# A change to a kernel

A Trainium2 kernel in Tile. Each change is traced through the code before it is run; then its result is given, and at the end why.

## The inputs

From the reference program:

~~~python
D_MODEL = 1024
BATCH = 1
SEQ = 1024
DEPTH = 1
ATT_HEADS = 8
HEAD_DIM = 64
D_ATT = ATT_HEADS * HEAD_DIM
Q_BLOCK = 128
ATT_SCALE = HEAD_DIM ** -0.5
FORGET_BIAS_MEAN = 2.0
D_CONV = 256
CONV_WIDTH = 31
POOL_WINDOWS = (2, 4, 8, 16)
N_POOL = len(POOL_WINDOWS)
POOL_GROUP = 64
D_POOL = N_POOL * POOL_GROUP
D_MIX = D_ATT + D_CONV + D_POOL
D_IN = 3 * D_ATT + ATT_HEADS + 2 * D_CONV + D_POOL
D_FF = 2816
FFN_CONV_WIDTH = 3
EPS = 1e-6
NEG = -1e30
DA_HEADS = 4
DA_QK = DA_HEADS * 2 * HEAD_DIM
DA_V = DA_HEADS * 2 * HEAD_DIM
NA_HEADS = 8
NA_W = NA_HEADS * HEAD_DIM
GRID_W = 64
NA_ROWS = 8
NA_COLS = 16
D_FF_2 = int(math.ceil(8 * D_MODEL / 3 / 256) * 256)
IN_COLS = 2 * DA_QK + DA_V + 3 * NA_W + 2 * D_MODEL
NEG_2 = -1e30
_drawn_inputs = setup_inputs
def setup_inputs(seed=0):
    out = dict(first_inputs(seed))
    for name, value in second_inputs(seed + 1).items():
        if name != "x":
            out[name + "_2"] = value
    return out
def setup_inputs(seed=0):
    import zlib
    import numpy as np
    out = dict(_drawn_inputs(seed))
    spreads = {}
    factors = {'norm1_g': 2.802,
     'q_norm_g': 8.0,
     'k_norm_g': 8.0,
     'conv_ln_g': 12.213,
     'conv_ln_b': 11.513,
     'norm2_g': 3.092,
     'lambda_q1_2': 8.0,
     'subln_w_2': 23.155,
     'rpb_2': 25.915,
     'post_mix_w_2': 19.899,
     'pre_ffn_w_2': 13.922,
     'post_ffn_w_2': 27.422,
     'conv_dw_b': 4.28}
    for name, (base, spread) in spreads.items():
        noise = np.random.default_rng([zlib.crc32(name.encode()), seed]).standard_normal(out[name].shape)
        drawn = base * np.exp(spread * noise) if base else spread * noise
        out[name] = __import__('jax').numpy.asarray(drawn.astype(out[name].dtype))
    for name, factor in factors.items():
        out[name] = (out[name] * factor).astype(out[name].dtype)
    return out
~~~

## The kernel

This version passes the check below. Parts that the changes do not touch are left out, as marked.

~~~python
from contextlib import ExitStack
import numpy as np
import concourse.bass as bass
import concourse.tile as tile
from concourse import mybir
from concourse.masks import make_identity
F32 = mybir.dt.float32
F32R = mybir.dt.float32r
AF = mybir.ActivationFunctionType
ALU = mybir.AluOpType
AX = mybir.AxisListType
PSUM = bass.MemoryType.PSUM
DRAM = bass.MemoryType.DRAM
P = 128
S = 1024
D = 1024
NB = S // P
# ... lines 18 to 31 left out
CAUSAL = [(0, i + 1) for i in range(NB)]
NEIGH = [(0, 4), (0, 4), (0, 5), (1, 5), (2, 5), (3, 5), (4, 4), (4, 4)]
def shape_constants():
# ... lines 35 to 41 left out
    ok = np.repeat(np.tile(col_in[:, None, :], (1, 2, 1))[:, None], 12, axis=1)
# ... lines 43 to 53 left out
            inv[g * 64:(g + 1) * 64, j, 16] = 1.0 / w
    return {
        "c_alibi": np.ascontiguousarray(alibi, dtype=np.float32),
# ... lines 57 to 62 stand in the diff
        self.probe = probe or (lambda name, ap: None)
        self.stop = stop
        e = ctx.enter_context
        self.cpool = e(tc.tile_pool(name="consts", bufs=1))
        self.small = e(tc.tile_pool(name="small", bufs=6))
        self.dram = e(tc.tile_pool(name="dram", bufs=1, space=DRAM))
# ... lines 69 to 74 stand in the diff
            kw["space"] = space
        return self.tc.tile_pool(**kw)
    def bufs_of(self, tag):
        b = {"fa": 2, "up": 3}.get(tag)
        return {} if b is None else {"bufs": b}
    def n(self, base):
        self.uid += 1
        return f"{base}_{self.uid}"
    def sm(self, w=1, tag="st", bufs=None):
        return self.small.tile([P, w], F32, tag=f"{tag}{w}", name=self.n(tag), bufs=bufs)
    def mm(self, out, lhsT, rhs, start, stop):
        self.nc.tensor.matmul(out, lhsT, rhs, start=start, stop=stop)
    def mm3(self, out, lh, ll, rh, rl, start, stop):
        self.mm(out, lh, rh, start, False)
        self.mm(out, lh, rl, False, False)
        self.mm(out, ll, rh, False, stop)
# ... lines 91 to 96 left out
        raw = self.wpool.tile([P, 1024], F32, tag="wr", name=self.n("wr"), bufs=2)
# ... lines 98 to 103 left out
    def load_cols(self, W, col, nk=8, k0=0, w=P, **kw):
        n = nk * w
        hi, lo = self.load_w([(lambda r: r[:, :n].rearrange("p (k m) -> p k m", k=nk),
                               W[k0 * P:(k0 + nk) * P, col:col + w].rearrange("(k p) m -> p k m", p=P))],
                             n=n, **kw)
        return (hi.rearrange("p (k m) -> p k m", k=nk), lo.rearrange("p (k m) -> p k m", k=nk))
    def rsqrt(self, ms, scale, w=1):
# ... lines 111 to 117 left out
        t = self.cpool.tile([P, D], F32, tag="gB", name=self.n("gB"), bufs=1)
        self.nc.sync.dma_start(out=t, in_=vec.partition_broadcast(P))
        return t
    def new_hT(self):
        hi = [self.hpool.tile([P, 8, 512], F32R, tag="hTh", name=self.n("hTh")) for _ in range(2)]
        lo = [self.hpool.tile([P, 8, 512], F32R, tag="hTl", name=self.n("hTl")) for _ in range(2)]
        return hi, lo
    def norm_T(self, i, src, gB, hT, pool, ps, xtag="xs", ttag="tr"):
        nc = self.nc
        xs = pool.tile([P, D], F32, tag=xtag, name=self.n("xs"), **self.bufs_of(xtag))
        ms = self.sm(1, "ms")
        nc.scalar.activation(out=xs, in_=src, func=AF.Square, accum_out=ms)
        r = self.rsqrt(ms, 1.0 / D)
        nc.vector.scalar_tensor_tensor(out=xs, in0=src, scalar=r, in1=gB, op0=ALU.mult, op1=ALU.mult)
        hf, b4 = divmod(i, 4)
        for c4 in range(2):
            tr = ps.tile([P, 512], F32, tag=ttag, name=self.n("tr"), **self.bufs_of(ttag))
            for c in range(4):
                nc.tensor.transpose(tr[:, c * P:(c + 1) * P], xs[:, (c4 * 4 + c) * P:(c4 * 4 + c + 1) * P], self.ident)
            dst = (slice(None), slice(c4 * 4, c4 * 4 + 4), slice(b4 * P, b4 * P + P))
            tv = tr.rearrange("p (c t) -> p c t", c=4)
            nc.scalar.copy(out=hT[0][hf][dst], in_=tv)
            nc.vector.tensor_tensor(out=hT[1][hf][dst], in0=tv, in1=hT[0][hf][dst].bitcast(F32), op=ALU.subtract)
    def lin_b(self, ps, w, hT, half, nk=8, k0=0, m=P):
        hi, lo = w
        for k in range(nk):
            self.mm3(ps, hi[:, k, :m], lo[:, k, :m], hT[0][half][:, k0 + k, :], hT[1][half][:, k0 + k, :],
                     k == 0, k == nk - 1)
    def lin_a(self, ps, ws, hT, blk):
# ... lines 147 to 149 left out
        for hi, lo in ws:
            for j in range(hi.shape[1]):
                xh, xl = hT[0][hf][:, k, sl], hT[1][hf][:, k, sl]
                self.mm(ps, xh, hi[:, j, :], k == 0, False)
                self.mm(ps, xh, lo[:, j, :], False, False)
                self.mm(ps, xl, hi[:, j, :], False, k == 7)
                k += 1
    def consts(self):
        nc, I, c = self.nc, self.I, self.cpool
        self.ident = c.tile([P, P], F32, tag="ident", name="ident")
# ... lines 160 to 165 stand in the diff
        self.vT = c.tile([P, nrow], F32, tag="vT", name="vT")
# ... lines 167 to 173 stand in the diff
                nc.sync.dma_start(out=st[o:o + r, :], in_=I[name].rearrange("o (r p) -> (o r) p", p=P))
                self.vcol[name] = o
                o += r
            for name in ("q_norm_g", "k_norm_g"):
                for j in range(2):
# ... lines 179 to 185 stand in the diff
            nc.sync.dma_start(out=cd, in_=I["conv_dw_w"][0])
            for j in range(2):
                nc.tensor.transpose(tp[:, 64 + j * 32:64 + j * 32 + 31], cd[:, j * P:(j + 1) * P], self.ident[:31, :31])
            nc.vector.tensor_copy(self.dwT, tp[:, 64:128].rearrange("p (j t) -> p j t", j=2)[:, :, :31])
            fd = sp.tile([2 * NF, 3, P], F32, tag="fd", name="fd")
            nc.sync.dma_start(out=fd, in_=I["ffn_dw_w"][0].rearrange("j (c p) -> c j p", p=P))
            for j in range(3):
                nc.tensor.transpose(tp[:, 128 + j * 64:128 + j * 64 + 2 * NF], fd[:, j, :], self.ident[:2 * NF, :2 * NF])
            nc.vector.tensor_copy(self.fdw, tp[:, 128:320].rearrange("p (j c) -> p j c", j=3)[:, :, :2 * NF])
        q = self.vcol["q_norm_g"]
        nc.vector.tensor_scalar(out=self.vT[:, q:q + 1], in0=self.vT[:, q:q + 1], scalar1=-0.125, scalar2=None, op0=ALU.mult)
        s = self.vcol["subln_w_2"]
        li = 1.0 - (0.8 - 0.6)
        nc.vector.tensor_scalar(out=self.vT[:, s:s + 1], in0=self.vT[:, s:s + 1], scalar1=li, scalar2=None, op0=ALU.mult)
    def vec(self, name, j=0):
        o = self.vcol[name] + j
# ... lines 202 to 209 stand in the diff
        else:
            nc.scalar.activation(out=nh, in_=ps_tile, func=AF.Identity, scale=scale)
            nc.vector.scalar_tensor_tensor(out=nl, in0=ps_tile, scalar=scale, in1=nh.bitcast(F32),
                                           op0=ALU.mult, op1=ALU.subtract)
        cs = slice(half * 512, half * 512 + 512)
        nc.sync.dma_start(out=dst[0, :, cs], in_=nh.bitcast(F32))
        nc.sync.dma_start(out=dst[1, :, cs], in_=nl.bitcast(F32))
    def load_stacks(self, pool, qd, kd, lane, bufs=2):
        nc = self.nc
        out = []
        for tag, src in (("QS", (qd[0], qd[1])), ("KH", (kd[0], kd[0])), ("KL", (kd[1], kd[1]))):
            t = pool.tile([P, S], F32R, tag=tag, name=self.n(tag), bufs=bufs)
            for j in range(2):
                nc.sync.dma_start(out=t[j * 64:(j + 1) * 64, :].bitcast(F32), in_=src[j][lane:lane + 64, :])
            out.append(t)
        return out
    def score_rows(self, st, qb, kb0, nb, in1, t, ps):
        nc = self.nc
        QS, KH, KL = st
# ... lines 229 to 235 stand in the diff
            self.mm(sc[:, :nn], q, KL[:, k0:k0 + nn], False, True)
            for a, b, ap in in1(b0 * P, b0 * P + nn):
                m2 = self.sm(1, "mx")
                nc.vector.tensor_tensor_reduce(out=t[:, a:b], in0=sc[:, a - b0 * P:b - b0 * P], in1=ap,
                                               op0=ALU.add, op1=ALU.min, scale=1.0, scalar=m, accum_out=m2)
                m = m2
        s = self.sm(1, "sum")
        nc.scalar.activation(out=t[:, :nb * P], in_=t[:, :nb * P], func=AF.Exp, scale=-1.0, bias=m, accum_out=s)
        return s
# ... lines 245 to 256 stand in the diff
                    nc.gpsimd.tensor_scalar(out=t[:, :nb * P], in0=t[:, :nb * P], scalar1=r, scalar2=1.0,
                                            op0=ALU.mult, op1=ALU.mult)
                    ts[qb] = t
                q0 = 2 * j
                kbs = sorted({k for qb in ts for k in range(spans[qb][0], sum(spans[qb]))})
                pieces = []
                for kb in kbs:
                    qs = [qb for qb in (q0, q0 + 1) if spans[qb][0] <= kb < sum(spans[qb])]
# ... lines 265 to 267 left out
                for pc in pieces:
                    if used + len(pc[1]) > 4:
                        banks.append(cur)
                        cur, used = [], 0
                    cur.append(pc)
                    used += len(pc[1])
                banks.append(cur)
                first = True
                for bk in banks:
                    tr = ps.tile([P, 512], F32, tag="tr", name=self.n("tr"))
                    o = 0
                    for kb, qs in bk:
                        for qb in qs:
                            c = (kb - spans[qb][0]) * P
                            nc.tensor.transpose(tr[:, o * P:(o + 1) * P], ts[qb][:, c:c + P], self.ident)
# ... lines 283 to 286 left out
                    nc.scalar.copy(out=ph[:, :w], in_=tr[:, :w])
                    nc.vector.tensor_tensor(out=pl[:, :w], in0=tr[:, :w], in1=ph[:, :w].bitcast(F32), op=ALU.subtract)
                    o = 0
                    for kb, qs in bk:
                        c0 = (j % 2) * 256 + (qs[0] - q0) * P
                        n = len(qs) * P
                        last = (kb, qs) == pieces[-1]
                        self.mm(pv[:, c0:c0 + n], V[:, kb, :], ph[:, o * P:o * P + n], first, False)
                        self.mm(pv[:, c0:c0 + n], V[:, kb, :], pl[:, o * P:o * P + n], False, last)
# ... lines 296 to 305 stand in the diff
        nh = 256 // hd
        for b2 in range(4):
            pt = ps.tile([P, 512], F32, tag="mm", name=self.n("mm"))
            for b in range(2):
                self.lin_a(pt[:, b * 256:(b + 1) * 256], ws, hT, b2 * 2 + b)
            vs = pool.tile([P, 2 * nh, 2, hd], F32R, tag="vst", name=self.n("vst"), bufs=1)
            pv = pt.rearrange("p (g e) -> p g e", e=hd)
            nc.scalar.copy(out=vs[:, :, 0, :], in_=pv)
            nc.vector.tensor_tensor(out=vs[:, :, 1, :], in0=pv, in1=vs[:, :, 0, :].bitcast(F32), op=ALU.subtract)
            for h in range(nh):
# ... lines 316 to 321 stand in the diff
        dr = self.dram
        hT = self.new_hT()
        self.mixD = dr.tile([8, P, S], F32, tag="mixD", name="mixD")
        qD = dr.tile([4, 2, P, S], F32, tag="qD", name="qD")
        kD = dr.tile([4, 2, P, S], F32, tag="kD", name="kD")
        vD = dr.tile([8, P, NB, P], F32, tag="vD", name="vD")
# ... lines 328 to 352 stand in the diff
                        V = pb.tile([P, NB, P], F32R, tag="V", name=self.n("V"))
                        nc.sync.dma_start(out=V.bitcast(F32), in_=vD[h])
                        cB = pb.tile([P, S], F32, tag="cB", name=self.n("cB"))
                        nc.sync.dma_start(out=cB, in_=cumD[h].partition_broadcast(P))
                        cG = pb.tile([P, NB, P], F32, tag="cG", name=self.n("cG"))
# ... lines 358 to 360 left out
                        def in1(qb, cB=cB, cG=cG):
                            def f(a, b):
                                d = qb * P
                                r = []
                                if a < min(b, d):
                                    r.append((a, min(b, d), cB[:, a:min(b, d)]))
                                if b > d:
# ... lines 368 to 375 stand in the diff
        nc.sync.dma_start(out=raw, in_=W[:, 1536:1544].rearrange("(k p) m -> p k m", p=P))
        hi = pc.tile([P, 8, 8], F32R, tag="fgh", name="fgh")
        lo = pc.tile([P, 8, 8], F32R, tag="fgl", name="fgl")
        self.split(raw, hi, lo)
        bf = pc.tile([8, 1], F32, tag="bf", name="bf")
        nc.sync.dma_start(out=bf, in_=self.I["b_f"].rearrange("o h -> h o"))
        z = pc.tile([8, S], F32, tag="fz", name="fz")
        for h in range(2):
# ... lines 384 to 389 stand in the diff
        nc.scalar.activation(out=e, in_=a, func=AF.Exp, scale=-1.0)
        u = pc.tile([8, S], F32, tag="fu", name="fu")
        nc.vector.tensor_scalar(out=u, in0=e, scalar1=1.0, scalar2=None, op0=ALU.add)
        nc.scalar.activation(out=a, in_=u, func=AF.Ln)
        nc.vector.scalar_tensor_tensor(out=e, in0=u, scalar=-1.0, in1=e, op0=ALU.add, op1=ALU.subtract)
        nc.scalar.activation(out=u, in_=a, func=AF.Exp, scale=-1.0)
        nc.vector.tensor_tensor(out=e, in0=e, in1=u, op=ALU.mult)
        nc.vector.tensor_tensor(out=a, in0=a, in1=e, op=ALU.subtract)
        nc.vector.scalar_tensor_tensor(out=z, in0=z, scalar=0.0, in1=a, op0=ALU.min, op1=ALU.subtract)
# ... lines 399 to 428 stand in the diff
            for b2 in range(2):
                tr = ps.tile([P, 512], F32, tag="tr", name=self.n("tr"))
                for b in range(2):
                    for j in range(2):
                        c = h * 512 + (b2 * 2 + b) * P
                        nc.tensor.transpose(tr[:, (b * 2 + j) * P:(b * 2 + j + 1) * P], acc[j][:, c:c + P], self.ident)
                for b in range(2):
                    sl = tr[:, b * 256:(b + 1) * 256]
# ... lines 437 to 441 left out
                    nc.vector.tensor_scalar(out=xn[:, b2 * 2 + b, :], in0=sl, scalar1=mv[:, 0:1], scalar2=r,
                                            op0=ALU.subtract, op1=ALU.mult)
            hs = []
            for j in range(2):
                tr = ps.tile([P, 512], F32, tag="tr", name=self.n("tr"))
                for b in range(4):
                    nc.tensor.transpose(tr[:, b * P:(b + 1) * P], xn[:, b, j * P:(j + 1) * P], self.ident)
                s = pc.tile([P, 512], F32, tag=f"hs{j}", name=self.n("hs"))
                nc.scalar.activation(out=s, in_=tr, func=AF.Silu, scale=self.vec("conv_ln_g", j), bias=self.vec("conv_ln_b", j))
                hs.append(s)
            for m in range(2):
                pt = ps.tile([P, 512], F32, tag="mm", name=self.n("mm"))
                for j in range(2):
                    self.mm(pt, pw[:, j, m * P:(m + 1) * P], hs[j], j == 0, j == 1)
# ... lines 456 to 461 stand in the diff
        nc.sync.dma_start(out=inv, in_=I["c_pool_inv"].rearrange("p (j t) -> p j t", j=2))
        wp = pc.tile([P, 2, P], F32, tag="wp", name="wp")
        nc.vector.memset(wp, 0.0)
        for j in range(2):
            for g in range(2):
                nc.sync.dma_start(out=wp[g * 64:(g + 1) * 64, j, g * 64:(g + 1) * 64], in_=I["pool_w"][0, 2 * j + g])
        Z = 16
        for j in range(2):
            w = self.load_cols(W, 2056 + j * P)
            u = pc.tile([P, Z + S], F32, tag="pu", name=self.n("pu"))
            nc.vector.memset(u[:, 0:Z], 0.0)
            for h in range(2):
# ... lines 474 to 479 stand in the diff
                nx = pc.tile([P, Z + S], F32, tag=("ps0", "ps1")[i % 2], name=self.n("psm"))
                nc.vector.memset(nx[:, 0:Z], 0.0)
                pr = sums[width]
                nc.gpsimd.tensor_tensor(out=nx[:, Z:], in0=pr[:, Z:], in1=pr[:, Z - width:Z + S - width], op=ALU.add)
                width *= 2
                sums[width] = nx
            dd = pc.tile([P, S], F32, tag="pd", name=self.n("pd"))
            for g in range(2):
                sl = slice(g * 64, (g + 1) * 64)
                sw = sums[WINDOWS[2 * j + g]]
                nc.vector.tensor_tensor(out=dd[sl, 0:16], in0=sw[sl, Z:Z + 16], in1=inv[sl, j, 0:16], op=ALU.mult)
                nc.vector.tensor_tensor(out=dd[sl, 0:16], in0=dd[sl, 0:16], in1=u[sl, Z:Z + 16], op=ALU.subtract)
                nc.vector.scalar_tensor_tensor(out=dd[sl, 16:], in0=sw[sl, Z + 16:], scalar=inv[sl, j, 16:17],
                                               in1=u[sl, Z + 16:], op0=ALU.mult, op1=ALU.subtract)
            for h in range(2):
                pt = ps.tile([P, 512], F32, tag="mm", name=self.n("mm"))
                self.mm(pt, wp[:, j, :], dd[:, h * 512:(h + 1) * 512], True, True)
                o = pc.tile([P, 512], F32, tag="mo", name=self.n("mo"), bufs=2)
                nc.scalar.activation(out=o, in_=pt, func=AF.Identity, scale=self.vec("pool_scale", j))
                nc.sync.dma_start(out=self.mixD[6 + j][:, h * 512:(h + 1) * 512], in_=o)
    def qk_unit(self, W, pr, hT, ps, pa, qD, kD):
        nc = self.nc
        ws = []
        for i in range(2):
            rows = W[i * 512:(i + 1) * 512]
            parts = []
            for j in range(2):
                c = j * 512 + pr * P
                parts.append((lambda r, j=j: r.rearrange("p (k m) -> p k m", k=4)[:, :, j * P:(j + 1) * P],
                              rows[:, c:c + P].rearrange("(k p) m -> p k m", p=P)))
            hi, lo = self.load_w(parts)
            ws.append((hi.rearrange("p (k m) -> p k m", k=4), lo.rearrange("p (k m) -> p k m", k=4)))
        for half in range(2):
            qn = []
            for b2 in range(2):
# ... lines 515 to 535 stand in the diff
        nc.sync.dma_start(out=raw, in_=src)
        for h in range(2):
            self.split(raw[:, h * 512:(h + 1) * 512], hT[0][h][:, c, :], hT[1][h][:, c, :], nc.vector)
    def out1(self, xpool):
        nc, I = self.nc, self.I
        W = I["w_out"][0]
        mT = self.new_hT()
        for c in (4, 5, 6, 7, 0, 1, 2, 3):
            self.split_T(self.mixD[c], mT, c)
        ps = self.ps_mix
        self.x1 = []
        for i in range(NB):
            t = xpool.tile([P, D], F32, tag="x1", name=self.n("x1"), bufs=NB)
            nc.sync.dma_start(out=t, in_=I["x"][0, i * P:(i + 1) * P, :])
            self.x1.append(t)
        gB = self.bcast_row(I["norm2_g"][0])
        hT = None
        order = (4, 5, 6, 7, 0, 1, 2, 3)
        with self.pool("p2", 2) as pp:
            for dh in range(2):
                ws = []
                for k in order:
                    ws.append(self.load_w([(lambda r: r[:, :512], W[k * P:(k + 1) * P, dh * 512:(dh + 1) * 512])],
                                          n=512, pool=pp, th="woh", tl="wol", bufs=12))
                for i in range(NB):
                    hf, b4 = divmod(i, 4)
                    pt = ps.tile([P, 512], F32, tag="mm", name=self.n("mm"))
                    for n, k in enumerate(order):
                        sl = slice(b4 * P, b4 * P + P)
                        xh, xl = mT[0][hf][:, k, sl], mT[1][hf][:, k, sl]
                        self.mm(pt, xh, ws[n][0], n == 0, False)
                        self.mm(pt, xh, ws[n][1], False, False)
                        self.mm(pt, xl, ws[n][0], False, n == 7)
                    xs = self.x1[i][:, dh * 512:(dh + 1) * 512]
                    nc.vector.tensor_tensor(out=xs, in0=pt, in1=xs, op=ALU.add)
# ... lines 571 to 630 left out
    def qk_b(self, W, qc, kc, hT, ps, pa, qdst, kdst):
        for col, dst, scale in ((qc, qdst, -0.125), (kc, kdst, None)):
            w = self.load_cols(W, col)
            for h in range(2):
                pt = ps.tile([P, 512], F32, tag="mm", name=self.n("mm"))
                self.lin_b(pt, w, hT, h)
                self.nat_store(pt, h, dst, pa, scale)
    def lam(self):
        nc, I, c = self.nc, self.I, self.cpool
        lt = c.tile([P, 4, 64], F32, tag="lt", name="lt")
        for j, name in enumerate(("lambda_q1_2", "lambda_k1_2", "lambda_q2_2", "lambda_k2_2")):
            nc.sync.dma_start(out=lt[:, j, :], in_=I[name][0].partition_broadcast(P))
        pr = c.tile([P, 2, 64], F32, tag="lp", name="lp")
        nc.vector.tensor_tensor(out=pr, in0=lt[:, 0:4:2, :], in1=lt[:, 1:4:2, :], op=ALU.mult)
        e = c.tile([P, 2], F32, tag="le", name="le")
        nc.vector.tensor_reduce(out=e, in_=pr, op=ALU.add, axis=AX.X)
# ... lines 647 to 649 left out
        nc.vector.tensor_scalar(out=self.neglam, in0=self.neglam, scalar1=-(0.8 - 0.6), scalar2=None, op0=ALU.add)
    def diff_head(self, h, qD, kD, vD, pool, ps, yD):
        nc = self.nc
        Nt = pool.tile([P, 1920], F32, tag="ali", name=self.n("ali"), bufs=1)
        nc.sync.dma_start(out=Nt, in_=self.I["c_alibi"][h])
        st = [self.load_stacks(pool, qD, kD, 64 * m, bufs=3) for m in range(2)]
        V = pool.tile([P, NB, 256], F32R, tag="V", name=self.n("V"), bufs=2)
        nc.sync.dma_start(out=V.bitcast(F32), in_=vD)
        for g in range(2):
            outs = []
            for qb in range(4 * g, 4 * g + 4):
# ... lines 661 to 664 left out
                for m in range(2):
                    tt = pool.tile([P, S], F32, tag="t", name=self.n("t"), bufs=4)
                    sm.append(self.score_rows(st[m], qb, 0, NB, in1, tt, ps))
                    t.append(tt)
                r0, r1, c1 = self.sm(1, "r0"), self.sm(1, "r1"), self.sm(1, "c1")
                nc.vector.reciprocal(out=r0, in_=sm[0])
# ... lines 671 to 677 stand in the diff
                        kb = b4 * 4 + b
                        nc.tensor.transpose(tr[:, b * P:(b + 1) * P], t[0][:, kb * P:(kb + 1) * P], self.ident)
                    ph = pool.tile([P, 512], F32R, tag="ph", name=self.n("ph"), bufs=2)
                    pl = pool.tile([P, 512], F32R, tag="pl", name=self.n("pl"), bufs=2)
                    nc.scalar.copy(out=ph, in_=tr)
                    nc.vector.tensor_tensor(out=pl, in0=tr, in1=ph.bitcast(F32), op=ALU.subtract)
                    for b in range(4):
                        kb = b4 * 4 + b
                        sl = slice(b * P, (b + 1) * P)
                        self.mm(pv[:, :256], ph[:, sl], V[:, kb, :], kb == 0, False)
                        self.mm(pv[:, :P], pl[:, sl], V[:, kb, 0:P], False, kb == NB - 1)
                o = pool.tile([P, P], F32, tag="o", name=self.n("o"), bufs=6)
                tmp = pool.tile([P, P], F32, tag="ot", name=self.n("ot"), bufs=2)
                nc.scalar.activation(out=tmp, in_=pv[:, P:256], func=AF.Identity, scale=r0)
                nc.vector.scalar_tensor_tensor(out=o, in0=pv[:, :P], scalar=r0, in1=tmp, op0=ALU.mult, op1=ALU.add)
                ms = self.sm(1, "oms")
                nc.scalar.activation(out=tmp, in_=o, func=AF.Square, accum_out=ms)
                r = self.rsqrt(ms, 1.0 / P)
                nc.vector.tensor_scalar(out=o, in0=o, scalar1=r, scalar2=None, op0=ALU.mult)
                outs.append(o)
            tr = ps.tile([P, 512], F32, tag="tr", name=self.n("tr"))
            for b in range(4):
                nc.tensor.transpose(tr[:, b * P:(b + 1) * P], outs[b], self.ident)
            ya = pool.tile([P, 512], F32, tag="ya", name=self.n("ya"), bufs=1)
            nc.scalar.activation(out=ya, in_=tr, func=AF.Identity, scale=self.vec("subln_w_2"))
            nc.sync.dma_start(out=yD[:, g * 512:(g + 1) * 512], in_=ya)
    def rpb_rows(self, pool):
# ... lines 705 to 708 left out
        nc.sync.dma_start(out=rp[:, 48:79], in_=self.I["rpb_2"][0].rearrange("h d c -> (h d) c"))
        nc.sync.dma_start(out=self.repD.rearrange("r (q c) -> r q c", q=64),
                          in_=rp.unsqueeze(1).to_broadcast([120, 64, 127]))
    def na_bias(self, h, pool, mask):
# ... lines 713 to 717 left out
            nc.sync.dma_start(out=F[qr * 64:(qr + 1) * 64, :].rearrange("p (d k) -> p d k", d=14), in_=src)
        N = pool.tile([P, 12 * P], F32, tag="N", name=self.n("N"), bufs=2)
        nc.gpsimd.tensor_tensor(out=N[:, :7 * P], in0=mask[:, :7 * P], in1=F, op=ALU.subtract)
# ... lines 721 to 726 stand in the diff
        qD = dr.tile([8, 2, P, S], F32, tag="q2D", name="q2D")
        kD = dr.tile([8, 2, P, S], F32, tag="k2D", name="k2D")
        vaD = dr.tile([4, P, NB, 256], F32, tag="vaD", name="vaD")
        vbD = dr.tile([8, P, NB, P], F32, tag="vbD", name="vbD")
        self.yD = dr.tile([8, P, S], F32, tag="yD", name="yD")
# ... lines 732 to 742 stand in the diff
            qka(0)
            with self.pool("p3d", 2) as pd:
                self.rpb_rows(pd)
                for h in range(4):
                    self.diff_head(h, qD[h], kD[h], vaD[h], pd, ps, self.yD[h])
# ... lines 748 to 752 left out
                        qkb(0)
                        vb(0)
            with self.pool("p3n", 2) as pn:
# ... lines 756 to 762 stand in the diff
                        V = pn.tile([P, NB, P], F32R, tag="V", name=self.n("V"))
                        nc.sync.dma_start(out=V.bitcast(F32), in_=vbD[h])
                        N = self.na_bias(h, pn, mask)
# ... lines 766 to 773 stand in the diff
                        vb(1)
                for c in range(16):
                    w = self.load_cols(W, 3072 + c * P)
# ... lines 777 to 783 stand in the diff
        nc, I, ps = self.nc, self.I, self.ps_mix
        Wa, Wb = I["w_branch_a_2"][0], I["w_branch_b_2"][0]
        mT = self.new_hT()
        with self.pool("p4", 2) as pp:
            yh = [pp.tile([P, 8, 512], F32R, tag="yh", name=self.n("yh")) for _ in range(2)]
            yl = [pp.tile([P, 8, 512], F32R, tag="yl", name=self.n("yl")) for _ in range(2)]
            for c in range(8):
                self.split_T(self.yD[c], (yh, yl), c)
            for m in range(8):
# ... lines 793 to 797 left out
                gs = []
                for j in range(2):
                    g = pp.tile([P, S], F32, tag=f"g{j}", name=self.n("g"))
                    nc.sync.dma_start(out=g, in_=self.gD[8 * j + m])
                    nc.scalar.activation(out=g, in_=g, func=AF.Sigmoid)
                    gs.append(g)
                for h in range(2):
                    hs = slice(h * 512, (h + 1) * 512)
                    for j in range(2):
                        pt = ps.tile([P, 512], F32, tag="mm", name=self.n("mm"))
                        ww = (w[0][:, 4 * j:4 * j + 4, :], w[1][:, 4 * j:4 * j + 4, :])
                        self.lin_b(pt, ww, (yh, yl), h, nk=4, k0=4 * j)
                        nc.vector.tensor_tensor(out=gs[j][:, hs], in0=pt, in1=gs[j][:, hs], op=ALU.mult)
                    nc.gpsimd.tensor_tensor(out=gs[0][:, hs], in0=gs[0][:, hs], in1=gs[1][:, hs], op=ALU.add)
                    self.split(gs[0][:, hs], mT[0][h][:, m, :], mT[1][h][:, m, :], nc.vector)
        return mT
    def out2(self, mT, xD, yD):
        nc, I, ps = self.nc, self.I, self.ps_mix
        W = I["w_out_2"][0]
        gp = self.bcast_row(I["post_mix_w_2"][0])
        hT = None
        with self.pool("p5", 2) as pp:
# ... lines 820 to 829 left out
                    pt = ps.tile([P, 512], F32, tag="mm", name=self.n("mm"))
# ... lines 831 to 843 left out
    def post_norm(self, o, g, xr, pool, tag):
        nc = self.nc
        jk = pool.tile([P, D], F32, tag=tag, name=self.n("jk"), **self.bufs_of(tag))
        ms = self.sm(1, "ms")
# ... lines 848 to 851 left out
def build(ctx, tc, I, out, probe=None, stop=None):
# ... lines 853 to 860 left out
        net.ps_mix = ps_ctx.enter_context(net.pool("ps_mix", 2, PSUM))
# ... lines 862 to 866 left out
        hT = net.out1(xp)
# ... lines 868 to 872 left out
        gB = net.bcast_row(I["pre_mix_w_2"][0])
# ... lines 874 to 884 left out
        net.ps_mix = ps
# ... lines 886 to 891 left out
        hT = net.out2(mT, x2D, x3D)
# ... lines 893 to 897 left out
        gB = net.bcast_row(I["post_ffn_w_2"][0])
# ... lines 899 to 922 left out
~~~

## The check

Each version is built for the chip and then run in the instruction-level simulator with its race detector on. The run must end, and the outputs must be finite and agree with the reference within bounds. A version can fail by a data race, a semaphore race, a deadlock, NaN or inf, wrong values, a read of memory that it has not written, or a refusal by the build. The simulator fills memory that was never written with NaN and refuses most reads of bytes that still belong to an earlier tile. Tile gives a tile its slot at its first write; tiles of one tag take their slots in the order in which the code first writes them, while other ready work may be reordered; a deadlock over slots is found when the kernel is built.

## Change 1, to the kernel above

~~~diff
--- before.py
+++ after.py
@@ -57,6 +57,9 @@
         "c_na_mask": np.ascontiguousarray(na_mask, dtype=np.float32),
         "c_pool_inv": np.ascontiguousarray(inv.reshape(P, 34), dtype=np.float32),
     }
+def drain(gen):
+    for _ in gen:
+        pass
 class Net:
     def __init__(self, ctx, tc, I, out, probe=None, stop=None):
         self.tc, self.nc, self.I, self.out = tc, tc.nc, I, out
@@ -69,6 +72,8 @@
         self.hpool = e(tc.tile_pool(name="hT", bufs=2))
         self.wpool = e(tc.tile_pool(name="w", bufs=3))
         self.uid = 0
+        self.hp = {}
+        self.nat = 3
     def pool(self, name, bufs=1, space=None):
         kw = dict(name=name, bufs=bufs, reuse_waits="tile")
         if space is not None:
@@ -160,6 +165,8 @@
         make_identity(nc, self.ident)
         self.mhalf = c.tile([P, 1], F32, tag="mhalf", name="mhalf")
         nc.vector.memset(self.mhalf, -0.5)
+    def vec_consts(self):
+        nc, I, c = self.nc, self.I, self.cpool
         rows = [("conv_dw_b", 2), ("conv_ln_g", 2), ("conv_ln_b", 2), ("pool_scale", 2),
                 ("b_gate_2", 16), ("subln_w_2", 1)]
         nrow = sum(r for _, r in rows) + 2
@@ -167,7 +174,7 @@
         self.vcol = {}
         self.dwT = c.tile([P, 2, 31], F32, tag="dwT", name="dwT")
         self.fdw = c.tile([P, 3, 2 * NF], F32, tag="fdw", name="fdw")
-        with self.pool("cst") as sp, self.pool("cst_ps", 1, PSUM) as pp:
+        with self.pool("cst") as sp:
             st = sp.tile([nrow, P], F32, tag="st", name="st")
             o = 0
             for name, r in rows:
@@ -179,7 +186,7 @@
                     nc.sync.dma_start(out=st[o:o + 1, j * 64:j * 64 + 64], in_=I[name])
                 self.vcol[name] = o
                 o += 1
-            tp = pp.tile([P, 512], F32, tag="tp", name="tp")
+            tp = self.ps_mix.tile([P, 512], F32, tag="tr", name="tp")
             nc.tensor.transpose(tp[:, :nrow], st, self.ident[:nrow, :nrow])
             nc.vector.tensor_copy(self.vT, tp[:, :nrow])
             cd = sp.tile([31, 256], F32, tag="cd", name="cd")
@@ -202,8 +209,8 @@
         return self.vT[:, o:o + 1]
     def nat_store(self, ps_tile, half, dst, pool, scale):
         nc = self.nc
-        nh = pool.tile([P, 512], F32R, tag="nh", name=self.n("nh"), bufs=2)
-        nl = pool.tile([P, 512], F32R, tag="nl", name=self.n("nl"), bufs=2)
+        nh = pool.tile([P, 512], F32R, tag="nh", name=self.n("nh"), bufs=self.nat)
+        nl = pool.tile([P, 512], F32R, tag="nl", name=self.n("nl"), bufs=self.nat)
         if scale is None:
             nc.scalar.copy(out=nh, in_=ps_tile)
             nc.vector.tensor_tensor(out=nl, in0=ps_tile, in1=nh.bitcast(F32), op=ALU.subtract)
@@ -229,7 +236,7 @@
         m = 3e38
         for b0 in range(0, nb, 4):
             nn = min(4, nb - b0) * P
-            sc = ps.tile([P, 512], F32, tag="sc", name=self.n("sc"))
+            sc = ps.tile([P, 512], F32, tag="sc", name=self.n("sc"), bufs=3)
             k0 = (kb0 + b0) * P
             q = QS[:, qb * P:(qb + 1) * P]
             self.mm(sc[:, :nn], q, KH[:, k0:k0 + nn], True, False)
@@ -245,12 +252,14 @@
     def attn_head(self, st, V, lane, spans, in1, pool, ps, dst):
         nc = self.nc
         for g in range(2):
-            pv = ps.tile([P, 512], F32, tag="pv", name=self.n("pv"))
+            pv = ps.tile([P, 512], F32, tag="pv", name=self.n("pv"), bufs=1)
             for j in (2 * g, 2 * g + 1):
                 ts = {}
                 for qb in (2 * j, 2 * j + 1):
                     kb0, nb = spans[qb]
-                    t = pool.tile([P, max(n for _, n in spans) * P], F32, tag="t", name=self.n("t"), bufs=3)
+                    w = max(spans[2 * j][1], spans[2 * j + 1][1])
+                    t = pool.tile([P, w * P], F32, tag=f"t{w}", name=self.n("t"),
+                                  bufs=2 * len({jj for jj in range(4) if max(spans[2 * jj][1], spans[2 * jj + 1][1]) == w}))
                     s = self.score_rows(st, qb, kb0, nb, in1(qb), t, ps)
                     r = self.sm(1, "rs")
                     nc.vector.reciprocal(out=r, in_=s)
@@ -296,10 +305,11 @@
                         first = False
                         o += len(qs)
             other = 64 - lane
-            tmp = pool.tile([P, 512], F32, tag="pvt", name=self.n("pvt"), bufs=1)
+            tmp = pool.tile([P, 512], F32, tag="pvt", name=self.n("pvt"), bufs=2)
             nc.scalar.copy(out=tmp[lane:lane + 64, :], in_=pv[other:other + 64, :])
-            nc.vector.tensor_tensor(out=dst[lane:lane + 64, g * 512:(g + 1) * 512], in0=pv[lane:lane + 64, :],
+            nc.vector.tensor_tensor(out=tmp[lane:lane + 64, :], in0=pv[lane:lane + 64, :],
                                     in1=tmp[lane:lane + 64, :], op=ALU.add)
+            nc.sync.dma_start(out=dst[lane:lane + 64, g * 512:(g + 1) * 512], in_=tmp[lane:lane + 64, :])
     def v_unit(self, W, col, hT, ps, pool, dst, hd):
         nc = self.nc
         ws = [self.load_cols(W, col, nk=4, k0=4 * i, w=256) for i in range(2)]
@@ -316,6 +326,7 @@
                 nc.sync.dma_start(
                     out=dst[h][:, b2 * 2:b2 * 2 + 2, :],
                     in_=vs.rearrange("p (b h) t e -> p b h (t e)", b=2)[:, :, h, :].bitcast(F32))
+            yield
     def mix1(self):
         nc, I, tc = self.nc, self.I, self.tc
         W = I["w_in"][0]
@@ -328,25 +339,37 @@
         cumD = dr.tile([8, S], F32, tag="cumD", name="cumD")
         ps = self.ps_mix
         gB = self.bcast_row(I["norm1_g"][0])
+        def vu(g):
+            return self.v_unit(W, 1024 + 256 * g, hT, ps, pa, [vD[4 * g + h] for h in range(4)], 64)
+        def qku(pr):
+            return self.qk_unit(W, pr, hT, ps, pa, qD, kD)
         with self.pool("p1a") as pa:
             with self.pool("xin", 3) as px:
+                units = [vu(0), qku(0)]
                 for i in range(NB):
                     xt = px.tile([P, D], F32, tag="xt", name=self.n("xt"))
                     nc.sync.dma_start(out=xt, in_=I["x"][0, i * P:(i + 1) * P, :])
                     self.norm_T(i, xt, gB, hT, px, ps)
+                    if i == 3:
+                        self.vec_consts()
+                    if i % 2 == 1:
+                        for u in units:
+                            next(u, None)
+                for u in units:
+                    drain(u)
             with self.pool("conv", 1) as pc:
-                self.fgate(W, hT, pc, ps, cumD)
-                self.conv_branch(W, hT, pc, ps)
-                self.pool_branch(W, hT, pc, ps)
+                bg = self.conv_tail(pc, ps)
+                drain(self.conv_in(W, hT, pc, ps, 0))
+                for u in (self.conv_in(W, hT, pc, ps, 1), self.fgate(W, hT, pc, ps, cumD),
+                          self.pool_branch(W, hT, pc, ps), vu(1), qku(1)):
+                    for _ in u:
+                        for _ in range(4):
+                            next(bg, None)
+                drain(bg)
             with self.pool("p1b", 2) as pb:
-                self.v_unit(W, 1024, hT, ps, pa, [vD[h] for h in range(4)], 64)
-                self.qk_unit(W, 0, hT, ps, pa, qD, kD)
                 for pr in range(4):
-                    if pr + 1 < 4:
-                        self.qk_unit(W, pr + 1, hT, ps, pa, qD, kD)
-                    if pr == 0:
-                        self.v_unit(W, 1280, hT, ps, pa, [vD[4 + h] for h in range(4)], 64)
-                    dst = pb.tile([P, S], F32, tag="attc", name=self.n("attc"))
+                    if 1 <= pr < 3:
+                        drain(qku(pr + 1))
                     for hh in range(2):
                         h = 2 * pr + hh
                         st = self.load_stacks(pb, qD[pr], kD[pr], hh * 64)
@@ -368,8 +391,7 @@
                                     r.append((d, d + P, cG[:, qb, :]))
                                 return r
                             return f
-                        self.attn_head(st, V, hh * 64, CAUSAL, in1, pb, ps, dst)
-                    nc.sync.dma_start(out=self.mixD[pr], in_=dst)
+                        self.attn_head(st, V, hh * 64, CAUSAL, in1, pb, ps, self.mixD[pr])
     def fgate(self, W, hT, pc, ps, cumD):
         nc = self.nc
         raw = pc.tile([P, 8, 8], F32, tag="fgr", name="fgr")
@@ -384,6 +406,8 @@
             pt = ps.tile([P, 512], F32, tag="mm", name=self.n("mm"))
             self.lin_b(pt[0:8, :], (hi, lo), hT, h, m=8)
             nc.scalar.activation(out=z[:, h * 512:(h + 1) * 512], in_=pt[0:8, :], func=AF.Identity, bias=bf)
+            if h == 0:
+                yield
         a = pc.tile([8, S], F32, tag="fa", name="fa")
         nc.vector.scalar_tensor_tensor(out=a, in0=z, scalar=-1.0, in1=z, op0=ALU.mult, op1=ALU.max)
         e = pc.tile([8, S], F32, tag="fe", name="fe")
@@ -399,30 +423,38 @@
         nc.vector.memset(u, 1.0)
         nc.vector.tensor_tensor_scan(out=e, data0=u, data1=z, initial=0.0, op0=ALU.mult, op1=ALU.add)
         nc.sync.dma_start(out=cumD, in_=e)
-    def conv_branch(self, W, hT, pc, ps):
+        yield
+    def conv_in(self, W, hT, pc, ps, j):
+        nc = self.nc
+        wb = self.load_cols(W, 1544 + 256 + j * P)
+        wa = self.load_cols(W, 1544 + j * P)
+        hp = pc.tile([P, 30 + S], F32, tag=f"hp{j}", name=self.n("hp"))
+        self.hp[j] = hp
+        nc.gpsimd.memset(hp[:, 0:30], 0.0)
+        for h in range(2):
+            pt = ps.tile([P, 512], F32, tag="mm", name=self.n("mm"))
+            self.lin_b(pt, wb, hT, h)
+            sg = pc.tile([P, 512], F32, tag="sg", name=self.n("sg"), bufs=2)
+            nc.scalar.activation(out=sg, in_=pt, func=AF.Sigmoid)
+            yield
+            pt = ps.tile([P, 512], F32, tag="mm", name=self.n("mm"))
+            self.lin_b(pt, wa, hT, h)
+            nc.vector.tensor_tensor(out=hp[:, 30 + h * 512:30 + (h + 1) * 512], in0=pt, in1=sg, op=ALU.mult)
+            yield
+    def conv_tail(self, pc, ps):
         nc, I = self.nc, self.I
         pw = pc.tile([P, 2, 256], F32, tag="pw", name="pw")
         nc.sync.dma_start(out=pw, in_=I["conv_pw_w"][0].rearrange("(k p) m -> p k m", p=P))
         acc = []
         for j in range(2):
-            wb = self.load_cols(W, 1544 + 256 + j * P)
-            wa = self.load_cols(W, 1544 + j * P)
-            hp = pc.tile([P, 30 + S], F32, tag=f"hp{j}", name=self.n("hp"))
-            nc.vector.memset(hp[:, 0:30], 0.0)
-            for h in range(2):
-                pt = ps.tile([P, 512], F32, tag="mm", name=self.n("mm"))
-                self.lin_b(pt, wb, hT, h)
-                sg = pc.tile([P, 512], F32, tag="sg", name=self.n("sg"), bufs=2)
-                nc.scalar.activation(out=sg, in_=pt, func=AF.Sigmoid)
-                pt = ps.tile([P, 512], F32, tag="mm", name=self.n("mm"))
-                self.lin_b(pt, wa, hT, h)
-                nc.vector.tensor_tensor(out=hp[:, 30 + h * 512:30 + (h + 1) * 512], in0=pt, in1=sg, op=ALU.mult)
+            hp = self.hp[j]
             ac = pc.tile([P, S], F32, tag=f"ac{j}", name=self.n("ac"))
             nc.vector.tensor_scalar(out=ac, in0=hp[:, 0:S], scalar1=self.dwT[:, j, 0:1], scalar2=self.vec("conv_dw_b", j),
                                     op0=ALU.mult, op1=ALU.add)
             for t in range(1, 31):
                 nc.vector.scalar_tensor_tensor(out=ac, in0=hp[:, t:t + S], scalar=self.dwT[:, j, t:t + 1], in1=ac,
                                                op0=ALU.mult, op1=ALU.add)
+                yield
             acc.append(ac)
         for h in range(2):
             xn = pc.tile([P, 4, 256], F32, tag="xn", name=self.n("xn"), bufs=1)
@@ -456,6 +488,7 @@
                 o = pc.tile([P, 512], F32, tag="mo", name=self.n("mo"), bufs=2)
                 nc.scalar.copy(out=o, in_=pt)
                 nc.sync.dma_start(out=self.mixD[4 + m][:, h * 512:(h + 1) * 512], in_=o)
+            yield
     def pool_branch(self, W, hT, pc, ps):
         nc, I = self.nc, self.I
         inv = pc.tile([P, 2, 17], F32, tag="pinv", name="pinv")
@@ -474,6 +507,7 @@
                 pt = ps.tile([P, 512], F32, tag="mm", name=self.n("mm"))
                 self.lin_b(pt, w, hT, h)
                 nc.scalar.copy(out=u[:, Z + h * 512:Z + (h + 1) * 512], in_=pt)
+                yield
             sums = {1: u}
             width = 1
             for i in range(2 * j + 2):
@@ -515,21 +549,23 @@
                 pt = ps.tile([P, 512], F32, tag="mm", name=self.n("mm"))
                 for b in range(2):
                     self.lin_a(pt[:, b * 256:(b + 1) * 256], ws, hT, half * 4 + b2 * 2 + b)
-                sq = pa.tile([P, 512], F32, tag="sq", name=self.n("sq"), bufs=1)
-                nc.scalar.activation(out=sq, in_=pt, func=AF.Square)
+                q = pa.tile([P, 512], F32, tag="qn", name=self.n("qn"), bufs=3)
+                nc.scalar.activation(out=q, in_=pt, func=AF.Square)
                 ms = self.sm(8, "qms")
-                nc.vector.tensor_reduce(out=ms, in_=sq.rearrange("p (g e) -> p g e", e=64), op=ALU.add, axis=AX.X)
+                nc.vector.tensor_reduce(out=ms, in_=q.rearrange("p (g e) -> p g e", e=64), op=ALU.add, axis=AX.X)
                 r = self.rsqrt(ms, 1.0 / 64, 8)
-                q = pa.tile([P, 512], F32, tag="qn", name=self.n("qn"), bufs=3)
                 nc.vector.tensor_tensor(out=q.rearrange("p (g e) -> p g e", e=64), in0=pt.rearrange("p (g e) -> p g e", e=64),
                                         in1=r.unsqueeze(2).to_broadcast([P, 8, 64]), op=ALU.mult)
                 qn.append(q)
+                if b2 == 0:
+                    yield
             for j, (dst, g) in enumerate(((qD, "q_norm_g"), (kD, "k_norm_g"))):
                 tr = ps.tile([P, 512], F32, tag="tr", name=self.n("tr"))
                 for b in range(4):
                     nc.tensor.transpose(tr[:, b * P:(b + 1) * P],
                                         qn[b // 2][:, (b % 2) * 256 + j * P:(b % 2) * 256 + (j + 1) * P], self.ident)
                 self.nat_store(tr, half, dst[pr], pa, self.vec(g))
+            yield
     def split_T(self, src, hT, c):
         nc = self.nc
         raw = self.wpool.tile([P, 1024], F32, tag="wr", name=self.n("wr"), bufs=2)
@@ -671,7 +707,7 @@
                 nc.vector.reciprocal(out=r1, in_=sm[1])
                 nc.vector.tensor_scalar(out=c1, in0=sm[0], scalar1=r1, scalar2=self.neglam, op0=ALU.mult, op1=ALU.mult)
                 nc.vector.scalar_tensor_tensor(out=t[0], in0=t[1], scalar=c1, in1=t[0], op0=ALU.mult, op1=ALU.add)
-                pv = ps.tile([P, 512], F32, tag="pv", name=self.n("pv"))
+                pv = ps.tile([P, 512], F32, tag="pv", name=self.n("pv"), bufs=1)
                 for b4 in range(2):
                     tr = ps.tile([P, 512], F32, tag="tr", name=self.n("tr"))
                     for b in range(4):
@@ -721,6 +757,7 @@
         nc.gpsimd.tensor_tensor(out=N[:, 7 * P:], in0=mask[:, 7 * P:], in1=F[:, P:6 * P], op=ALU.subtract)
         return N
     def mix2(self, hT):
+        self.nat = 2
         nc, I = self.nc, self.I
         W = I["w_in_2"][0]
         dr, ps = self.dram, self.ps_mix
@@ -732,11 +769,11 @@
         self.gD = dr.tile([16, P, S], F32, tag="gD", name="gD")
         with self.pool("p3a") as pa:
             def va(g):
-                self.v_unit(W, 1024 + 256 * g, hT, ps, pa, [vaD[2 * g + h] for h in range(2)], P)
+                drain(self.v_unit(W, 1024 + 256 * g, hT, ps, pa, [vaD[2 * g + h] for h in range(2)], P))
             def qka(h):
                 self.qk_b(W, P * h, 512 + P * h, hT, ps, pa, qD[h], kD[h])
             def vb(g):
-                self.v_unit(W, 2560 + 256 * g, hT, ps, pa, [vbD[4 * g + h] for h in range(4)], 64)
+                drain(self.v_unit(W, 2560 + 256 * g, hT, ps, pa, [vbD[4 * g + h] for h in range(4)], 64))
             def qkb(p):
                 self.qk_b(W, 1536 + P * p, 2048 + P * p, hT, ps, pa, qD[4 + p], kD[4 + p])
             va(0)
@@ -756,7 +793,6 @@
                 mask = pn.tile([P, 12 * P], F32, tag="mask", name="mask", bufs=1)
                 nc.sync.dma_start(out=mask, in_=I["c_na_mask"])
                 for pr in range(4):
-                    dst = pn.tile([P, S], F32, tag="attc", name=self.n("attc"))
                     for hh in range(2):
                         h = 2 * pr + hh
                         st = self.load_stacks(pn, qD[4 + pr], kD[4 + pr], hh * 64)
@@ -766,8 +802,7 @@
                         def in1(qb, N=N):
                             off = (7 if 2 <= qb <= 5 else NEIGH[qb][0] - qb + 3) * P
                             return lambda a, b: [(a, b, N[:, off + a:off + b])]
-                        self.attn_head(st, V, hh * 64, NEIGH, in1, pn, ps, dst)
-                    nc.sync.dma_start(out=self.yD[4 + pr], in_=dst)
+                        self.attn_head(st, V, hh * 64, NEIGH, in1, pn, ps, self.yD[4 + pr])
                     if pr < 3:
                         qkb(pr + 1)
                     if pr == 0:
@@ -777,7 +812,7 @@
                     for h in range(2):
                         pt = ps.tile([P, 512], F32, tag="mm", name=self.n("mm"))
                         self.lin_b(pt, w, hT, h)
-                        g = pa.tile([P, 512], F32, tag="nh", name=self.n("gs"), bufs=2)
+                        g = pa.tile([P, 512], F32, tag="nh", name=self.n("gs"), bufs=self.nat)
                         nc.scalar.activation(out=g, in_=pt, func=AF.Identity, bias=self.vec("b_gate_2", c))
                         nc.sync.dma_start(out=self.gD[c][:, h * 512:(h + 1) * 512], in_=g)
     def merge2(self):
~~~

### Trace

Step 1. Hunks, in order.
- `drain`: exhausts a generator.
- `self.hp`, `self.nat = 3`: a dict, and the slot count of tags `nh`/`nl` (2 to 3; 2 again in `mix2`).
- `vec_consts`: split out of `consts`; `tp` moves to `ps_mix` tag `tr`.
- `score_rows`/`attn_head`/`diff_head`: `sc` to 3 banks, `pv` to 1; `t` becomes `t{w}`; `pvt` gets 2 slots, is summed in place and stored by DMA; `attc` goes.
- `v_unit`, `qk_unit`, `fgate`, `pool_branch`: generators. `qk_unit` drops `sq`.
- `conv_branch` splits into `conv_in` and `conv_tail`.
- `mix1`: interleaves `vu(0)` and `qku(0)` with the norm loop, and the conv tail with other units.
- `mix2`: drains `v_unit`; `attc` removed.

Step 2. PSUM. Tags of `ps_mix`: `tr` 2, `mm` 2, `sc` 3, `pv` 1, eight banks against eight before. The Trainium skill's PSUM page gives 8 banks per partition, so the printed tags fit.

Step 3. `vec_consts`: is `vT` read before it is written? Block i = 1 advances `qku(0)` only to `if b2 == 0: yield`, before `self.vec(g)`. At i = 3 `self.vec_consts()` precedes `next(u, None)`, so the first `self.vec("q_norm_g")` follows the copy and the scaling by -0.125. `dwT` is also set before the conv tail. Closed by the order of those two lines.

Step 4. Are the hT blocks there? At i = 1 `vu` b2 = 0 reads blocks 0, 1; at i = 3 blocks 2, 3; at i = 7 blocks 6, 7. `qku` reads `half * 4 + b2 * 2 + b`: 0-1, 2-3, 4-5, 6-7. Each was traced after its `norm_T`. Data order holds.

Step 5. Weight tiles in this interleave. `v_unit` begins `ws = [self.load_cols(W, col, nk=4, k0=4 * i, w=256) for i in range(2)]`: two hi/lo pairs with n = 1024, here wh1 and wh2, read by every `lin_a` up to b2 = 3. `qk_unit` loads two more through `load_w(parts)`: wh3 and wh4, read until half 1, b2 = 1. Formerly the units ran one after another, so two pairs were live at a time. Now `units = [vu(0), qku(0)]` alternate, and four pairs are live from i = 1 to i = 7. How many slots does the tag have?

Step 6. The pool is `tc.tile_pool(name="w", bufs=3)`, and `wr` alone visibly overrides with 2. The default in `load_w` is left out. Space can test whether four slots were possible in the passing code, whose heaviest printed phase is `diff_head` inside `p3a`.
- `p3d`: ali 7680, stacks 3·3·4096 = 36864, V 16384, t 16384, ph and pl 8192, o 3072, ot 1024, ya 2048: 91648.
- `p3a`: vst 4096, nh and nl 8192: 12288.
- hT: four tiles of 16384: 65536.
- gB: 4096. wr: 8192.
These come to 181760. The pairs at three slots add 24576, giving 206336; at four, 32768, giving 214528. The Trainium skill's SBUF page puts usable space at about 208 KiB, 212992 bytes. Four slots exceed that even before the small tiles and `ident`; three fit. The tag therefore has three slots, as the pool line says, given 4 KiB per tile as n = 1024 in fp32r requires.

Step 7. Run it with three slots and two `mm` banks A, B.
- i = 1, `vu`: wh1, wh2 and mm1 (A) are written; A is evacuated and released.
- i = 1, `qku`: wh3 takes the last slot. wh4 needs a slot. wh1 and wh2 have readers up to `vu` b2 = 3; wh3 has readers to the end of `qku`. mm2 (B) gets its first matmuls from `ws[0]` = wh3, but `lin_a` then needs `ws[1]` = wh4, so B stays occupied.
- i = 3, `vu` b2 = 1: mm3 takes A, completes with wh1 and wh2, releases A.
- i = 3, `qku` b2 = 1: mm4 takes A at best, again from wh3, and again cannot finish without wh4.
- i = 5, `vu` b2 = 2: mm5 needs a bank. A is held by mm4 and B by mm2.

Step 8. Can reordering escape? Tiles of one tag are first written in code order, so mm5 cannot overtake mm4, nor mm4 overtake mm2. If mm4 waits instead of taking A, mm5 still waits behind it. Releasing wh1 requires the read of `vu` b2 = 3, which writes mm7. The cycle is wh4 → release of wh1 → mm7 → mm5 → release of mm2 or mm4 → wh4. The `drain(u)` after the loop adds nothing, since both units are already past their last yield work by i = 7. No printed line breaks the cycle.

Step 9. Conv phase, briefly. `conv_in(1)`, `fgate`, `pool_branch`, `vu(1)` and `qku(1)` run one at a time, and `conv_tail` loads no weights from `wpool`; at most two pairs are live. `self.hp[0]` is set before `bg` first runs. By 16 steps `conv_in(1)` has finished, while j = 1 of the tail begins after 30. Eighteen yields times 4 is 72 steps against 62, then `drain(bg)`. No fault appears here.

Step 10. `t{w}`. CAUSAL gives w = 2, 4, 6, 8 with 2 slots each; NEIGH gives 4, 5, 5, 4 with 4 slots each. Two tiles are live per j, so slots suffice. CAUSAL total 20480 bytes against 12288; `attc` frees 8192. In `p1b`, taking two slots for `ph` and `pl` (that line is left out), `pb` is 81920 and `p1a` 22528: 104448 bytes, against 103936 plus the rpb row tile in the passing `p3d`. That is comparable; the hidden lines prevent an exact total.

Step 11. `pvt`. ScalarE fills `tmp[lane:lane+64]`, VectorE adds in place with a single PSUM input, and the DMA stores just those 64 rows; both lanes and both g cover `mixD[pr]` and `yD[4 + pr]`. All bytes stored were written.

Step 12. Weighing. The cycle of steps 7 and 8 depends on slot counts and code order, not timing, so it should be met on every schedule and be found while the kernel is built. The residual doubt is the hidden default in `load_w`, which the byte sum narrows to three slots. The forecast is a deadlock over the `wh`/`wl` slots and `mm` banks.

Verdict before the run: it deadlocks (chance of passing: 9 in 100).

### Result

The version deadlocked.

~~~text
DeadlockException: Deadlock detected!
Tile gB_1126_4942 (needed by I-4943, InstDMACopy from kernel.py::124) is waiting for a slot of tag 'gB' of pool 'consts' (bufs=1); all of that tag's slots are held by gB_5_103.
Tile wh_32_237 (needed by I-239, InstTensorCopy from kernel.py::98) is waiting for a slot of tag 'wh' of pool 'w' (bufs=3); all of that tag's slots are held by wh_21_161, wh_24_167, wh_29_230.
Tile wr_117_873 (needed by I-874, InstDMACopy from kernel.py::104) is waiting for a slot of tag 'wr' of pool 'w' (bufs=2); all of that tag's slots are held by wr_114_867, wr_31_234.
Tile xs_95_705 (needed by I-707, InstActivation from kernel.py::134) is waiting for a slot of tag 'xs' of pool 'xin' (bufs=3); all of that tag's slots are held by xs_67_519, xs_74_543, xs_88_681.
If the tiles on a line above must be live at the same time, raise bufs= for their tag or give some of them another tag.
  line 953, in kernel: with tile.TileContext(nc, schedule_with_timeline_sim=True) as tc:
~~~

## Trying a fix

Step 7 found it: wh_32 is the second `wh` tile of `qku(0)`; wh_21 and wh_24 are those of `vu(0)`, wh_29 the first of `qku(0)`, filling bufs=3. One alternating unit needs weight slots outside `wpool`; `px` closes before the tighter phases.

~~~diff
--- before.py
+++ after.py
@@ -311,7 +311,7 @@
                                     in1=tmp[lane:lane + 64, :], op=ALU.add)
             nc.sync.dma_start(out=dst[lane:lane + 64, g * 512:(g + 1) * 512], in_=tmp[lane:lane + 64, :])
-    def v_unit(self, W, col, hT, ps, pool, dst, hd):
-        nc = self.nc
-        ws = [self.load_cols(W, col, nk=4, k0=4 * i, w=256) for i in range(2)]
+    def v_unit(self, W, col, hT, ps, pool, dst, hd, wk={}):
+        nc = self.nc
+        ws = [self.load_cols(W, col, nk=4, k0=4 * i, w=256, **wk) for i in range(2)]
         nh = 256 // hd
         for b2 in range(4):
@@ -340,11 +340,11 @@
         ps = self.ps_mix
         gB = self.bcast_row(I["norm1_g"][0])
-        def vu(g):
-            return self.v_unit(W, 1024 + 256 * g, hT, ps, pa, [vD[4 * g + h] for h in range(4)], 64)
+        def vu(g, **wk):
+            return self.v_unit(W, 1024 + 256 * g, hT, ps, pa, [vD[4 * g + h] for h in range(4)], 64, wk)
         def qku(pr):
             return self.qk_unit(W, pr, hT, ps, pa, qD, kD)
         with self.pool("p1a") as pa:
             with self.pool("xin", 3) as px:
-                units = [vu(0), qku(0)]
+                units = [vu(0, pool=px, th="vwh", tl="vwl", bufs=2), qku(0)]
                 for i in range(NB):
                     xt = px.tile([P, D], F32, tag="xt", name=self.n("xt"))
~~~

`vu(0)` holds two pairs in `px`, `qku(0)` two of three in `wpool`, so neither waits on the other. The four 4096-byte tiles add 16384 bytes to a phase of about 149504 before constants, well below 212992. `out1` already passes these keywords to `load_w`, whose body is left out. A fault behind the deadlock remains possible, most likely space in `p1b`, which step 10 could not total. A pass is likely. Chance of passing: 83 in 100.

The patched version passed the check.

The run confirms that `vu(0)` and `qku(0)` can alternate once two weight pairs lie in `px`; the patched version was not run on a chip. This cures the fault for the check and keeps the interleave whole, giving up 16384 bytes of `px`. The try's "neither waits on the other" holds for the weight slots only: the two units still share the `wr` slots and the `mm` banks. The forecast's worry about space in `p1b` did not come true. No other printed place needs the same mend: the conv loop runs its weight-loading units one at a time.

## Why change 1 failed

The rule is the stated one of the check: a tile takes its slot at its first write, and tiles of one tag are first written in code order. A pair beyond the slots may wait for a release, as long as that release does not depend on the tile that waits. Here four pairs compete for three slots, and wh4 waits for `vu(0)` or `qku(0)` to finish; `qku(0)` itself needs wh4, and `vu(0)` cannot finish because, through shared tags, it comes behind tiles of `qku(0)` that need wh4. Before the change `v_unit` and `qk_unit` ran to their end one after another, and the second could take slots that the first had released.

On a chip. The build stops while the instructions are being ordered, so no program exists and nothing reaches a chip.

The trace in hindsight. Steps 5 to 7 decided it. Step 6 had to infer the slot count, because the default in `load_w` is left out; the message's bufs=3 settles it.

Steps 7 and 8 close the circle through `mm` banks, of which the message names none. The `xs` tiles that it lists as held point to a likely link that the trace did not follow: the shared `tr` tag. `qku(0)` writes `tr` tiles at i = 3 from `qn` tiles that wait for wh4, and block 4's `tr` tiles come after them in code order. Then block 4 cannot be transposed, and `vu`'s b2 = 2 lacks its input whatever the banks do.

Step 10's doubt about space is settled by the patched version, which keeps those tags.

To carry over. When generators that hold tiles of one tag are interleaved, count the slots that all of them hold at the same point of the code. Where the count exceeds the tag's `bufs`, follow every tag that they share with one another or with the surrounding loop, PSUM ones included, in code order of first write, and see whether the release that is waited for depends on the tile without a slot.
